# Split-precision query projection for the PEER layer (hi/lo f32r weights, smaller weight ring) and a restaggered final norm of the first token tile

A Trainium2 kernel in raw Bass, reviewed for correctness before it was run.

## The reference

~~~python
import math
import jax, jax.numpy as jnp
from jax import lax
import numpy as np
D_MODEL = 1024
BATCH = 1
SEQ = 512
DEPTH = 1
HEAD_DIM = 64
N_HEADS_TOTAL = D_MODEL // HEAD_DIM
A_HEADS = N_HEADS_TOTAL // 4
B_HEADS = 3 * N_HEADS_TOTAL // 8
C_HEADS = N_HEADS_TOTAL - A_HEADS - B_HEADS
C_KV_HEADS = 2
C_GROUP = C_HEADS // C_KV_HEADS
A_QK_DIM = HEAD_DIM // 2
A_V_DIM = HEAD_DIM
MOBA_BLOCK = 256
MOBA_TOPK = 3
MOBA_QCHUNK = 32
WINDOW = 128
DENSE_QBLOCK = 128
ALIBI_MAX = 8.0
A_Q_W = A_HEADS * 2 * A_QK_DIM
A_K_W = A_HEADS * 2 * A_QK_DIM
A_V_W = A_HEADS * A_V_DIM
B_W = B_HEADS * HEAD_DIM
C_Q_W = C_HEADS * HEAD_DIM
C_KV_W = C_KV_HEADS * HEAD_DIM
IN_WIDTH = A_Q_W + A_K_W + A_V_W + 3 * B_W + C_Q_W + 2 * C_KV_W
MIX_WIDTH = A_V_W + B_W + C_Q_W
PEER_HEADS = 8
PEER_NKEYS = 128
PEER_N = PEER_NKEYS * PEER_NKEYS
PEER_TOPK = 16
PEER_QDIM = 256
PEER_CHUNK = 128
N_MOD = 6
EPS = 1e-6
kernel_name = "hymba_diff_moba_swa_peer_adaln"
def rmsnorm(x, g):
    xf = x.astype(jnp.float32)
    y = xf * lax.rsqrt(jnp.mean(xf * xf, axis=-1, keepdims=True) + EPS)
    return (y * g.astype(jnp.float32)).astype(x.dtype)
def alibi_slopes():
    n = N_HEADS_TOTAL
    return 2.0 ** (-ALIBI_MAX * jnp.arange(1, n + 1, dtype=jnp.float32) / n)
def diff_attention(q, k, v, slopes, lam, lam_init, subln_g):
    B, S, H, _, dk = q.shape
    nq = S // DENSE_QBLOCK
    scale = dk ** -0.5
    pos_k = jnp.arange(S, dtype=jnp.float32)
    qb = q.reshape(B, nq, DENSE_QBLOCK, H, 2, dk).transpose(1, 0, 2, 3, 4, 5)
    def block(args):
        i, qi = args
        pos_q = (i * DENSE_QBLOCK + jnp.arange(DENSE_QBLOCK)).astype(jnp.float32)
        dist = pos_q[:, None] - pos_k[None, :]
        s = jnp.einsum('bqhmd,bshmd->bhmqs', qi, k).astype(jnp.float32) * scale
        s = jnp.where((dist >= 0)[None, None, None],
                      s - slopes[None, :, None, None, None] * dist[None, None, None], -jnp.inf)
        p = jax.nn.softmax(s, axis=-1)
        w = (p[:, :, 0] - lam * p[:, :, 1]).astype(v.dtype)
        return jnp.einsum('bhqs,bshd->bqhd', w, v)
    o = lax.map(block, (jnp.arange(nq), qb))
    o = o.transpose(1, 0, 2, 3, 4).reshape(B, S, H, -1)
    return rmsnorm(o, subln_g) * (1.0 - lam_init)
def moba_attention(q, k, v, slopes):
    B, S, H, d = q.shape
    L = MOBA_BLOCK
    nb = -(-S // L)
    Sp = nb * L
    pad = ((0, 0), (0, Sp - S), (0, 0), (0, 0))
    q = jnp.pad(q, pad)
    k = jnp.pad(k, pad)
    v = jnp.pad(v, pad)
    K = min(MOBA_TOPK, nb)
    nc = Sp // MOBA_QCHUNK
    scale = d ** -0.5
    kbh = k.reshape(B, nb, L, H, d).transpose(0, 3, 1, 2, 4)
    vbh = v.reshape(B, nb, L, H, d).transpose(0, 3, 1, 2, 4)
    kmean = jnp.mean(kbh.astype(jnp.float32), axis=3)
    gate = jnp.einsum('bshd,bhnd->bshn', q.astype(jnp.float32), kmean)
    q_blk = jnp.arange(Sp) // L
    past = jnp.arange(nb)[None, :] < q_blk[:, None]
    gate = jnp.where(past[None, :, None, :], gate, -jnp.inf)
    gsc, sel = lax.top_k(gate, K)
    valid = jnp.isfinite(gsc)
    b_idx = jnp.arange(B)[:, None, None, None]
    h_idx = jnp.arange(H)[None, None, :, None]
    offs = jnp.arange(L)
    KL = K * L
    def chunk(i):
        t0 = i * MOBA_QCHUNK
        qc = lax.dynamic_slice_in_dim(q, t0, MOBA_QCHUNK, axis=1)
        selc = lax.dynamic_slice_in_dim(sel, t0, MOBA_QCHUNK, axis=1)
        valc = lax.dynamic_slice_in_dim(valid, t0, MOBA_QCHUNK, axis=1)
        pos_q = (t0 + jnp.arange(MOBA_QCHUNK)).astype(jnp.float32)
        k_sel = kbh[b_idx, h_idx, selc]
        v_sel = vbh[b_idx, h_idx, selc]
        own = t0 // L
        k_own = lax.dynamic_index_in_dim(kbh, own, axis=2, keepdims=False)
        v_own = lax.dynamic_index_in_dim(vbh, own, axis=2, keepdims=False)
        s_sel = jnp.einsum('bqhd,bqhkld->bqhkl', qc, k_sel).astype(jnp.float32) * scale
        pos_sel = (selc[..., None] * L + offs).astype(jnp.float32)
        dist_sel = pos_q[None, :, None, None, None] - pos_sel
        s_sel = jnp.where(valc[..., None], s_sel - slopes[:, None, None] * dist_sel, -jnp.inf)
        pos_own = (own * L + offs).astype(jnp.float32)
        dist_own = pos_q[:, None] - pos_own[None, :]
        s_own = jnp.einsum('bqhd,bhld->bqhl', qc, k_own).astype(jnp.float32) * scale
        s_own = jnp.where((dist_own >= 0)[None, :, None, :],
                          s_own - slopes[:, None] * dist_own[None, :, None, :], -jnp.inf)
        s_all = jnp.concatenate([s_sel.reshape(B, MOBA_QCHUNK, H, KL), s_own], axis=-1)
        p = jax.nn.softmax(s_all, axis=-1).astype(v.dtype)
        p_sel = p[..., :KL].reshape(B, MOBA_QCHUNK, H, K, L)
        p_own = p[..., KL:]
        return (jnp.einsum('bqhkl,bqhkld->bqhd', p_sel, v_sel)
                + jnp.einsum('bqhl,bhld->bqhd', p_own, v_own))
    o = lax.map(chunk, jnp.arange(nc))
    return o.transpose(1, 0, 2, 3, 4).reshape(B, Sp, H, d)[:, :S]
def swa_sink_attention(q, k, v, slopes, sinks):
    B, S, Hq, d = q.shape
    W = WINDOW
    nb = S // W
    scale = d ** -0.5
    qb = q.reshape(B, nb, W, C_KV_HEADS, C_GROUP, d)
    def with_prev(t):
        tb = t.reshape(B, nb, W, C_KV_HEADS, d)
        prev = jnp.pad(tb, ((0, 0), (1, 0), (0, 0), (0, 0), (0, 0)))[:, :-1]
        return jnp.concatenate([prev, tb], axis=2)
    kb = with_prev(k)
    vb = with_prev(v)
    s = jnp.einsum('bnqhgd,bnkhd->bnhgqk', qb, kb).astype(jnp.float32) * scale
    qq = jnp.arange(W)
    kk = jnp.arange(2 * W)
    rel = (qq[:, None] + W - kk[None, :]).astype(jnp.float32)
    key_pos = jnp.arange(nb)[:, None] * W - W + kk[None, :]
    mask = (rel >= 0)[None] & (rel < W)[None] & (key_pos >= 0)[:, None, :]
    sl = slopes.reshape(C_KV_HEADS, C_GROUP)
    s = jnp.where(mask[None, :, None, None], s - sl[:, :, None, None] * rel, -jnp.inf)
    sink = jnp.broadcast_to(sinks.astype(jnp.float32).reshape(C_KV_HEADS, C_GROUP)[None, None, :, :, None, None],
                            s.shape[:-1] + (1,))
    p = jax.nn.softmax(jnp.concatenate([s, sink], axis=-1), axis=-1)[..., :-1].astype(v.dtype)
    o = jnp.einsum('bnhgqk,bnkhd->bnqhgd', p, vb)
    return o.reshape(B, S, Hq, d)
def mixer(h, w_in, w_out, lam, lam_init, subln_g, sinks):
    B, S, _ = h.shape
    proj = jnp.einsum('bsd,de->bse', h, w_in)
    cuts = np.cumsum([A_Q_W, A_K_W, A_V_W, B_W, B_W, B_W, C_Q_W, C_KV_W]).tolist()
    qa, ka, va, qb, kb, vb, qc, kc, vc = jnp.split(proj, cuts, axis=-1)
    slopes = alibi_slopes()
    sl_c = slopes[:C_HEADS]
    sl_a = slopes[C_HEADS:C_HEADS + A_HEADS]
    sl_b = slopes[C_HEADS + A_HEADS:]
    oa = diff_attention(qa.reshape(B, S, A_HEADS, 2, A_QK_DIM), ka.reshape(B, S, A_HEADS, 2, A_QK_DIM),
                        va.reshape(B, S, A_HEADS, A_V_DIM), sl_a, lam, lam_init, subln_g)
    ob = moba_attention(qb.reshape(B, S, B_HEADS, HEAD_DIM), kb.reshape(B, S, B_HEADS, HEAD_DIM),
                        vb.reshape(B, S, B_HEADS, HEAD_DIM), sl_b)
    oc = swa_sink_attention(qc.reshape(B, S, C_HEADS, HEAD_DIM), kc.reshape(B, S, C_KV_HEADS, HEAD_DIM),
                            vc.reshape(B, S, C_KV_HEADS, HEAD_DIM), sl_c, sinks)
    o = jnp.concatenate([oa.reshape(B, S, A_V_W), ob.reshape(B, S, B_W), oc.reshape(B, S, C_Q_W)], axis=-1)
    return jnp.einsum('bse,ed->bsd', o, w_out)
def peer_ffn(h, wq, sub_keys, u, v):
    B, S, D = h.shape
    T = B * S
    xs = h.reshape(T // PEER_CHUNK, PEER_CHUNK, D)
    def chunk(xc):
        q = jnp.einsum('td,de->te', xc, wq).reshape(PEER_CHUNK, PEER_HEADS, 2, PEER_QDIM // 2)
        s = jnp.einsum('thpd,hpnd->thpn', q, sub_keys).astype(jnp.float32)
        sv, si = lax.top_k(s, PEER_TOPK)
        cand = (sv[:, :, 0, :, None] + sv[:, :, 1, None, :]).reshape(PEER_CHUNK, PEER_HEADS, -1)
        cidx = (si[:, :, 0, :, None] * PEER_NKEYS + si[:, :, 1, None, :]).reshape(PEER_CHUNK, PEER_HEADS, -1)
        top, pos = lax.top_k(cand, PEER_TOPK)
        eidx = jnp.take_along_axis(cidx, pos, axis=-1)
        g = jax.nn.softmax(top, axis=-1)
        ue = u[eidx]
        ve = v[eidx]
        a = jax.nn.gelu(jnp.einsum('thkd,td->thk', ue, xc).astype(jnp.float32), approximate=False)
        return jnp.einsum('thk,thkd->td', (g * a).astype(ve.dtype), ve)
    return lax.map(chunk, xs).reshape(B, S, D)
def setup_inputs(seed: int = 0) -> dict:
    key = jax.random.key(seed)
    ks = jax.random.split(key, 20)
    f32 = jnp.float32
    D = D_MODEL
    def nrm(k, shape, scale):
        return jax.random.normal(k, shape, f32) * scale
    return {
        "x": nrm(ks[0], (BATCH, SEQ, D), 1.0),
        "c": nrm(ks[1], (BATCH, D), 1.0),
        "norm1_g": 1.0 + nrm(ks[2], (DEPTH, D), 0.02),
        "norm2_g": 1.0 + nrm(ks[3], (DEPTH, D), 0.02),
        "w_ada": nrm(ks[4], (DEPTH, D, N_MOD * D), 0.5 * D ** -0.5),
        "b_ada": nrm(ks[5], (DEPTH, N_MOD * D), 0.02),
        "w_in": nrm(ks[6], (DEPTH, D, IN_WIDTH), D ** -0.5),
        "w_out": nrm(ks[7], (DEPTH, MIX_WIDTH, D), MIX_WIDTH ** -0.5),
        "lam_q1": nrm(ks[8], (DEPTH, A_QK_DIM), 0.1),
        "lam_k1": nrm(ks[9], (DEPTH, A_QK_DIM), 0.1),
        "lam_q2": nrm(ks[10], (DEPTH, A_QK_DIM), 0.1),
        "lam_k2": nrm(ks[11], (DEPTH, A_QK_DIM), 0.1),
        "subln_g": 1.0 + nrm(ks[12], (DEPTH, A_V_DIM), 0.02),
        "sinks": nrm(ks[13], (DEPTH, C_HEADS), 0.5),
        "peer_wq": nrm(ks[14], (DEPTH, D, PEER_HEADS * PEER_QDIM), D ** -0.5),
        "peer_keys": nrm(ks[15], (DEPTH, PEER_HEADS, 2, PEER_NKEYS, PEER_QDIM // 2), (PEER_QDIM // 2) ** -0.5),
        "peer_u": nrm(ks[16], (DEPTH, PEER_N, D), D ** -0.5),
        "peer_v": nrm(ks[17], (DEPTH, PEER_N, D), (PEER_HEADS * PEER_TOPK) ** -0.5),
        "final_g": 1.0 + nrm(ks[18], (D,), 0.02),
    }
def reference(x, c, norm1_g, norm2_g, w_ada, b_ada, w_in, w_out, lam_q1, lam_k1, lam_q2, lam_k2,
              subln_g, sinks, peer_wq, peer_keys, peer_u, peer_v, final_g):
    cs = jax.nn.silu(c)
    for l in range(DEPTH):
        mod = jnp.einsum('bd,de->be', cs, w_ada[l]) + b_ada[l]
        sh1, sc1, g1, sh2, sc2, g2 = [m[:, None, :] for m in jnp.split(mod, N_MOD, axis=-1)]
        lam_init = 0.8 - 0.6 * math.exp(-0.3 * l)
        lam = (jnp.exp(jnp.sum(lam_q1[l].astype(jnp.float32) * lam_k1[l].astype(jnp.float32)))
               - jnp.exp(jnp.sum(lam_q2[l].astype(jnp.float32) * lam_k2[l].astype(jnp.float32))) + lam_init)
        h = rmsnorm(x, norm1_g[l]) * (1.0 + sc1) + sh1
        x = x + g1 * mixer(h, w_in[l], w_out[l], lam, lam_init, subln_g[l], sinks[l])
        h = rmsnorm(x, norm2_g[l]) * (1.0 + sc2) + sh2
        x = x + g2 * peer_ffn(h, peer_wq[l], peer_keys[l], peer_u[l], peer_v[l])
    return rmsnorm(x, final_g)
_drawn_inputs = setup_inputs
def setup_inputs(seed=0):
    import zlib
    import numpy as np
    out = dict(_drawn_inputs(seed))
    spreads = {}
    factors = {'norm1_g': 8.0,
     'norm2_g': 8.0,
     'b_ada': 3.997,
     'lam_q1': 64.0,
     'lam_k1': 64.0,
     'lam_q2': 6.187,
     'lam_k2': 8.0,
     'subln_g': 8.0,
     'sinks': 64.0,
     'peer_wq': 3.691,
     'peer_keys': 3.719,
     'peer_u': 4.102,
     'peer_v': 3.717,
     'final_g': 8.142}
    for name, (base, spread) in spreads.items():
        noise = np.random.default_rng([zlib.crc32(name.encode()), seed]).standard_normal(out[name].shape)
        drawn = base * np.exp(spread * noise) if base else spread * noise
        out[name] = __import__('jax').numpy.asarray(drawn.astype(out[name].dtype))
    for name, factor in factors.items():
        out[name] = (out[name] * factor).astype(out[name].dtype)
    return out
~~~

## The kernel before

This version passed the check below.

Parts that the change does not touch are left out, as marked.

~~~python
import numpy as np
import concourse.bass as bass
from concourse import mybir
from contextlib import ExitStack
P = 128
D, S = 1024, 512
KD = D // P
NT = S // P
HD = 64
NA, NB, NCH = 4, 6, 6
CG = NCH // 2
NHEADS = NA + NB + NCH
QK_TILES, V_COLS = 14, 768
IN_TILES = QK_TILES + V_COLS // P
PH, TOPK, NKEYS = 8, 16, 128
NCHUNK = NKEYS
GT = 1
DT = S - GT * P
GB = 32
RING = 6
AHEAD = 8
SPILL = 40
EARLY = SPILL + AHEAD
MAIN = NCHUNK - SPILL
EPS = 1e-6
LAM_INIT = 0.8 - 0.6
MASKED = -1e30
SLOPES = [2.0 ** (-8.0 * n / NHEADS) for n in range(1, NHEADS + 1)]
HEAD_ORDER = "ABCBACBCABCBACBC"
# ... lines 30 to 41 left out
def peer_block_kernel(nc, x, c_col, norm1_col, w_ada, b_ada, w_in, w_out, lam_vecs, subln_row, sinks_row,
                      norm2_row, wq, keys_t, peer_u, peer_v, u_t, final_row, out):
    f32, u32, f32r = mybir.dt.float32, mybir.dt.uint32, mybir.dt.float32r
    ALU, ACT, AX = mybir.AluOpType, mybir.ActivationFunctionType, mybir.AxisListType.X
    ctx = ExitStack()
    with ctx:
        def sb(name, shape, dt=f32):
            return ctx.enter_context(nc.sbuf_tensor(name, shape, dt))
        def sem(name):
            return ctx.enter_context(nc.semaphore(name))
# ... lines 52 to 60 left out
        qkT = at("qkT", 112, [P, QK_TILES, S])
        keys = at("keys", 140, [P, 2 * PH, NKEYS])
        a2_row = at("a2_row", 148, [P, D])
        sh2_row = at("sh2_row", 152, [P, D])
        v_sb = at("v_sb", 156, [P, NT, V_COLS])
        g1_row = at("g1_row", 168, [P, D])
        g2_row = at("g2_row", 172, [P, D])
        mod_acc = at("mod_acc", 176, [P, 2, 512])
        o_sb = at("o_sb", 180, [P, D])
        pT = at("pT", 104, [P, 2, S])
        oT = [at("oT0", 108, [P, 4, P]), at("oT1", 110, [P, 4, P])]
        a_act = at("a_act", 20, [P, AHEAD, DT])
        y0 = at("y0", 32, [P, D])
        g_in = at("g_in", 36, [P, 2, DT // GB, 4, GB])
        cols = at("cols", 36, [P, 3, DT])
        v_raw = at("v_raw", 48, [P, 2, D])
        h_hi = at("h_hi", 56, [P, KD, DT], f32r)
        h_lo = at("h_lo", 68, [P, KD, DT], f32r)
        u_raw = at("u_raw", 80, [P, 2, D])
        u_hi = at("u_hi", 88, [P, 2, D], f32r)
        u_lo = at("u_lo", 96, [P, 2, D], f32r)
        v_hi = at("v_hi", 112, [P, 2, D], f32r)
        v_lo = at("v_lo", 120, [P, 2, D], f32r)
        g_out = [at("g_out0", 112, [P, P, GB]), at("g_out1", 140, [P, P, GB])]
        hot_j = at("hot_j", 128, [P, 2, 4, P])
        hot_i = at("hot_i", 132, [P, 2, 4, P])
        w_f = at("w_f", 128, [P, DT])
        w_hi = at("w_hi", 130, [P, 2, DT], f32r)
        w_lo = at("w_lo", 133, [P, 2, DT], f32r)
        rows = [at(f"row{j}", k, [P, D]) for j, k in enumerate((104, 108, 140, 144, 148, 152, 156, 160,
                                                                     136, 164, 168, 176))]
# ... lines 92 to 111 left out
        MAPS = NA + NHEADS
# ... lines 113 to 145 left out
        qT = qkT[:, 8:11, :]
        bank = {n: ctx.enter_context(nc.psum_tensor("bank_" + n, [P, 512], f32))
                for n in ("S0", "S1", "S2", "T0", "T1", "O0", "O1", "G")}
        full = {n: sem("full_" + n) for n in bank}
        free = {n: sem("free_" + n) for n in bank}
        turn = {}
        fillings = dict.fromkeys(bank, 0)
        s_x, s_out = sem("x_loaded"), sem("out_stored")
        s_c, s_n1, s_lam, s_small = sem("c_loaded"), sem("norm1_loaded"), sem("lam_loaded"), sem("rows_loaded")
        s_ada = [sem("ada_loaded0"), sem("ada_loaded1")]
        s_win = [sem(f"w_loaded{j}") for j in range(8)]
        s_wout, s_keys, s_fin = sem("w_out_loaded"), sem("keys_loaded"), sem("final_loaded")
        s_wq = [sem(f"wq_loaded{j}") for j in range(6)]
        s_const = sem("constants_made")
        s_accd, s_modu, s_rows = sem("mod_summed"), sem("mod_used"), sem("mod_rows_ready")
        s_dv = sem("vector_steps")
        s_ce, s_ss, s_ms, s_std, s_xn = sem("exp_c"), sem("squares"), sem("mean_squares"), sem("std"), sem("xn_ready")
        s_rden = sem("denominators_inverted")
        s_lp, s_le = sem("lam_sums"), sem("lam_exps")
        s_nm, s_exp, s_es, s_comb = sem("nmax_ready"), sem("exp_done"), sem("sink_exp"), sem("probs_ready")
        s_pv = sem("pv_done")
        s_sso, s_so, s_o = sem("o_squares"), sem("o_std"), sem("o_ready")
        s_x1, s_h2 = sem("x1_ready"), sem("h2_ready")
        s_qTu, s_scu = sem("qT_used"), sem("scores_used")
        s_gd, s_ge, s_idx = sem("gate_shifted"), sem("gate_exp"), sem("experts_ready")
        s_got = [sem(f"row_got{j}") for j in range(2 * RING)]
        s_stg, s_clear = sem("staged"), sem("slots_cleared")
        s_dot, s_dgelu, s_wgt, s_acc = sem("row_dots"), sem("row_gelus"), sem("row_weights"), sem("row_sums")
        s_hhi, s_hlo = sem("h_hi_ready"), sem("h_lo_ready")
        s_u, s_v = [sem("u_loaded0"), sem("u_loaded1")], [sem("v_loaded0"), sem("v_loaded1")]
        s_uhi, s_ulo, s_vhi, s_vlo = sem("u_hi_ready"), sem("u_lo_ready"), sem("v_hi_ready"), sem("v_lo_ready")
# ... lines 177 to 183 left out
        gates = nc.dram_tensor("gates", [DT // GB, P, NCHUNK, GB], f32).ap()
        spill = nc.dram_tensor("spill", [SPILL, P, DT], f32).ap()
        y_bank = [[bank["S0"], bank["S1"]], [bank["S2"], bank["T0"]], [bank["T1"], bank["G"]]]
        def after(eng, s, n):
            if isinstance(n, int) and n < 1:
                return
            eng.wait_ge(s, n)
        def within(i, last=NCHUNK - 1):
            return not isinstance(i, int) or i <= last
        def chunk_loop(eng, body, turns=((0, 1), (1, 9), (9, 10), (10, 11), (11, 12), (12, 15), (15, 16))):
# ... lines 194 to 217 left out
        BEFORE = [[(0, 1), (1, 4), (4, 5)], [(6, 7)], [(8, 10), (10, 11)]]
# ... lines 219 to 241 left out
        JOBS = [(i, j) for i in range(NT) for j in range(NHEADS)]
# ... lines 243 to 245 left out
        ADA_ORDER = [1, 0, 2, 4, 3, 5]
        ADA_HALVES = [(s, b) for s in ADA_ORDER for b in range(2)]
        N = len(JOBS)
# ... lines 249 to 252 left out
        def _(pe):
# ... lines 254 to 264 left out
            for n in range(4):
                pe.wait_ge(s_accd, n + 1)
                for m in range(4):
# ... lines 268 to 270 left out
                    mm = pe.matmul(mcols[:, at:at + 1], b_half[0:1, n % 2, m * P:m * P + P], ones[0:1, 0:1],
                                   start=False, stop=True)
                mm.then_inc(full["G"] if n == 3 else s_modu, 1)
            for k in range(KD):
                b = f"T{k % 2}"
                ps = take(b, ("xT", k))
                for i in range(NT):
                    if k == 0:
                        pe.wait_ge(s_xn, i + 1)
                    mm = pe.transpose(ps[:, i * P:i * P + P], xn[:, i, k * P:k * P + P], ident[:, :])
                mm.then_inc(full[b], 1)
            def mod_row(n):
                ps = take("G", ("row", n))
                pe.wait_ge(s_accd, n + 1)
                pe.matmul(ps[:, :], ones[:, :], mod_acc[:, n % 2, :], start=True, stop=False)
                pe.matmul(ps[:, :], ones[0:1, :], b_half[0:1, n % 2, :], start=False, stop=True)\
                    .then_inc(full["G"], 1)
            for e in range(QK_TILES):
                b = f"S{e % 3}"
                ps = take(b, ("qk", e))
                pe.wait_ge(s_win[e % 8], 16 * (e // 8 + 1))
                for k in range(KD):
                    if e == 0:
                        emptied(("xT", k))
                    mm = pe.matmul(ps[:, :], ring_w[:, e % 8, k * P:k * P + P], hT[:, k, :],
                                   start=(k == 0), stop=(k == KD - 1))
                mm.then_inc(full[b], 1)
                if 2 <= e < 10:
                    mod_row(e + 2)
            for n in range(V_COLS // 256):
# ... lines 301 to 304 left out
                for i in range(NT):
                    b = f"O{i % 2}"
                    ps = take(b, ("v", n, i))
                    for k in range(KD):
                        mm = pe.matmul(ps[:, 0:256], hT[:, k, i * P:i * P + P], w[:, :, k, :],
                                       start=(k == 0), stop=(k == KD - 1))
                    mm.then_inc(full[b], 1)
            for e in range(QK_TILES - 3, QK_TILES):
                emptied(("qk", e))
            maps_done = [0]
            def scores(J):
                i, j = JOBS[J]
                kt = key_tiles(i, j)
                for m, (qt, kk, part, rows) in enumerate(plan[j][1]):
# ... lines 319 to 321 left out
                    pe.matmul(ps[:, 0:len(kt) * P], qkT[part:part + rows, qt, i * P:i * P + P],
                              qkT[part:part + rows, kk, kt[0] * P:(kt[-1] + 1) * P],
                              start=True, stop=True).then_inc(full[b], 1)
            def transpose_probs(J):
                i, j = JOBS[J]
# ... lines 327 to 332 left out
                for n, kt in enumerate(key_tiles(i, j)):
                    mm = pe.transpose(ps[:, n * P:n * P + P], Sb[:, first_map[J] % 8, n * P:n * P + P], ident[:, :])
                mm.then_inc(full[b], 1)
            def pv(J):
                i, j = JOBS[J]
# ... lines 338 to 345 left out
                for n, t in enumerate(kt):
                    mm = pe.matmul(ps[:, (j % 8) * HD:(j % 8) * HD + HD], pT[:, J % 2, n * P:n * P + P],
                                   v_sb[:, t, col:col + HD], start=(n == 0), stop=(n == len(kt) - 1))
                mm.then_inc(full[b] if j % 8 == 7 else s_pv, 1)
            def out_proj(i):
                for half in range(2):
# ... lines 352 to 354 left out
                    for n in range(4):
                        k = half * 4 + n
                        mm = pe.transpose(ps[:, n * P:n * P + P], o_sb[:, k * P:k * P + P], ident[:, :])
                    mm.then_inc(full[b], 1)
                if i == 0:
                    pe.wait_ge(s_wout, 16)
                emptied(("oT", i, 0))
                emptied(("oT", i, 1))
                for half, b in enumerate(("G", "T0")):
                    ps = take(b, ("y", i, half))
                    for k in range(KD):
                        mm = pe.matmul(ps[:, :], oT[k // 4][:, k % 4, :],
                                       w_outs[:, k, half * 512:half * 512 + 512],
                                       start=(k == 0), stop=(k == KD - 1))
                    mm.then_inc(full[b], 1)
            scores(0)
            for J in range(N + 6):
# ... lines 372 to 380 left out
            for k in range(KD):
                b = f"T{k % 2}"
                ps = take(b, ("h2T", k))
                for i in range(NT):
                    mm = pe.transpose(ps[:, i * P:i * P + P], h2[:, i, k * P:k * P + P], ident[:, :])
                mm.then_inc(full[b], 1)
            kb = ["T0", "T1", "O0", "O1"]
            def key_scores(e):
                emptied(("q", e))
                for i in range(NT):
                    ps = take(kb[i], ("sc", e // 4, i)) if e % 4 == 0 else bank[kb[i]]
                    mm = pe.matmul(ps[:, (e % 4) * P:(e % 4) * P + P], qT[:, e % 3, i * P:i * P + P], keys[:, e, :],
                                   start=True, stop=True)
                    if e % 4 == 3:
                        mm.then_inc(full[kb[i]], 1)
                if e % 4 != 3:
                    mm.then_inc(s_qTu, 1)
            for e in range(2 * PH):
                b = f"S{e % 3}"
                ps = take(b, ("q", e))
                pe.wait_ge(s_wq[e % 6], 16 * (e // 6 + 1))
                for k in range(KD):
                    if e == 0:
                        emptied(("h2T", k))
                    mm = pe.matmul(ps[:, :], ring_a[:, e % 6, k * P:k * P + P], hT[:, k, :],
                                   start=(k == 0), stop=(k == KD - 1))
                mm.then_inc(full[b], 1)
                if e == 0:
                    pe.wait_ge(s_keys, 16)
                if e >= 1:
                    key_scores(e - 1)
            key_scores(2 * PH - 1)
            def a_chunk(i, c, part=range(KD)):
                if not within(i):
                    return
                ps = bank[f"O{c % 2}"]
                if part[0] == 0:
                    after(pe, s_gelu, i - 1)
# ... lines 419 to 431 left out
            for k in range(KD):
                pe.wait_ge(s_hlo, k + 1)
                pe.wait_ge(s_hhi, k + 1)
            for tile in range(NT - GT):
                chunks_before(pe, BEFORE[tile], a_chunk)
                ps = take("G", ("cols", tile))
                pe.wait_ge(s_idx, tile + 1)
                for n, m in enumerate((key_f[:, tile + GT, 0, :], key_f[:, tile + GT, 1, :], gate[:, tile + GT, :])):
                    mm = pe.transpose(ps[:, n * P:n * P + P], m, ident[:, :])
                mm.then_inc(full["G"], 1)
                def block_gates(tb, parity, i, slot):
                    for b in range(GB // 4):
                        B = tb * (GB // 4) + b
# ... lines 445 to 471 left out
            chunk_loop(pe, both, ((0, 1), (1, 10), (10, 11), (11, 15), (15, 16)))
        def taken(eng, key):
            b, n = turn[key]
            eng.wait_ge(full[b], n)
            return bank[b]
        def emptied(eng, key):
# ... lines 478 to 492 left out
        def map_bufs_free(eng, m):
            if m >= 8:
                J = max(a for a in range(N) if first_map[a] <= m - 8)
                taken(eng, ("pT", J))
        @block.sync
        def _(sp):
# ... lines 499 to 508 left out
            def win(e):
                if e >= 8:
                    b, n = turn[("qk", e - 8)]
                    sp.wait_ge(full[b], n)
                sp.dma_start(ring_w[:, e % 8, :], w_in[e]).then_inc(s_win[e % 8], 16)
            sp.dma_start(x_sb[:, :, :], x[0].rearrange("(t p) d -> p t d", p=P)).then_inc(s_x, 16)
# ... lines 515 to 519 left out
                    ada(e)
            for e in range(8, IN_TILES):
                win(e)
                if e < 12:
                    ada(e)
            for i in (2, 3):
                b, n = turn[("v", 2, i)]
                sp.wait_ge(full[b], n)
            sp.dma_start(w_outs[:, :, :], w_out.rearrange("(k p) d -> p k d", p=P)).then_inc(s_wout, 16)
            sp.dma_start(keys[:, :, :], keys_t).then_inc(s_keys, 16)
            sp.wait_ge(s_accd, 12)
            for e in range(2 * PH):
                if e >= 6:
                    b, n = turn[("q", e - 6)]
                    sp.wait_ge(full[b], n)
                sp.dma_start(ring_a[:, e % 6, :], wq[e]).then_inc(s_wq[e % 6], 16)
            def load_u(i, c):
                if within(i):
                    after(sp, s_ulo, i - 1)
                    sp.dma_start(u_raw[:, c % 2, :], u_t[bass.ds(i, 1)].rearrange("o p d -> p (o d)"))\
                      .then_inc(s_u[c % 2], 16)
            def load_v(m, c, late):
                if within(m):
                    after(sp, s_vlo, m - 1)
                    sp.dma_start(v_raw[:, c % 2, :], peer_v[bass.ds(chunk_of(m, late) * P, P), :])\
                      .then_inc(s_v[c % 2], 16)
            def load_g(q, parity, late):
                if within(q, NCHUNK // 4 - 1):
                    after(sp, s_pw, 4 * (q - 1))
                    sp.dma_start(g_in[:, parity, :, :, :].rearrange("p b i t -> p b (i t)"),
# ... lines 550 to 555 left out
            for e in (13, 14, 15):
                b, n = turn[("q", e)]
                sp.wait_ge(full[b], n)
            load_u(0, 0)
            load_u(1, 1)
# ... lines 561 to 569 left out
            def loads(m, c, late, _):
                if isinstance(m, int) and m == MAIN:
                    sp.wait_ge(s_ulo, NCHUNK)
                    sp.dma_start(fin_row[:, :], final_row.partition_broadcast(P)).then_inc(s_fin, 16)
                load_v(m + 2, c, late)
# ... lines 575 to 584 left out
        def _(pool):
            pool.memset(ident[:, :], 0.0).then_inc(s_const, 1)
            pool.memset(ones[:, :], 1.0).then_inc(s_const, 1)
            pool.iota(ndist[:, :], [[1, S]], base=-(S - P), channel_multiplier=-1,
                      allow_small_or_imprecise_dtypes=True).then_inc(s_const, 1)
            pool.iota(iota16[:, :], [[1, TOPK]], base=0, channel_multiplier=0,
                      allow_small_or_imprecise_dtypes=True).then_inc(s_const, 1)
            pool.iota(iota_k[:, :], [[1, NKEYS]], base=0, channel_multiplier=0,
                      allow_small_or_imprecise_dtypes=True).then_inc(s_const, 1)
            pool.wait_ge(s_const, 5)
            pool.affine_select(out=ident[:, :], in_=ident[:, :], compare_op=ALU.not_equal, fill=1.0, base=0,
                               pattern=[[-1, P]], channel_multiplier=1).then_inc(s_const, 1)
            pool.affine_select(out=ndist[:, :], in_=ndist[:, :], compare_op=ALU.is_ge, fill=MASKED, base=S - P,
                               pattern=[[-1, S]], channel_multiplier=1).then_inc(s_const, 1)
            pool.wait_ge(s_const, 7)
            pool.affine_select(out=ndist_w[:, :], in_=ndist[:, 2 * P:4 * P], compare_op=ALU.is_ge, fill=MASKED,
                               base=-1, pattern=[[1, 2 * P]], channel_multiplier=-1).then_inc(s_const, 1)
            for k in range(KD):
                emptied(pool, ("h2T", k))
                pool.wait_ge(s_hhi, k + 1)
                pool.tensor_tensor(h_lo[:, k, :], hT[:, k, GT * P:S], h_hi[:, k, :].bitcast(f32), ALU.subtract)\
                    .then_inc(s_hlo, 1)
            def split_u(i, c):
                if not within(i):
                    return
                pool.wait_ge(s_uhi, i + 1)
                pool.tensor_tensor(u_lo[:, c % 2, :], u_raw[:, c % 2, :], u_hi[:, c % 2, :].bitcast(f32),
                                   ALU.subtract).then_inc(s_ulo, 1)
            split_u(0, 0)
            for tile in range(NT - GT):
                chunks_before(pool, BEFORE[tile], lambda i, c: split_u(i + 1, c + 1))
                gate_blocks(pool, tile, lambda tb, parity, i, slot: split_u(i + 1, parity + 1))
            def gather(n, c):
                if not within(n):
                    return
                place = place_of(n, c)
                if not isinstance(n, int) or n >= RING:
                    pool.wait_ge(s_dot, n + 1 - RING)
                    pool.sem_inc(s_clear, 1)
                    pool.wait_ge(s_acc, n + 1 - RING)
                    pool.sem_inc(s_clear, 1)
                pool.tensor_copy(stage[:, place:place + 1], eidx[:, bass.ds(n, 1)]).then_inc(s_stg, 1)
                pool.wait_ge(s_stg, n + 1)
                pool.sem_inc(s_clear, 1)
                for table, slot in ((peer_u, 2 * place), (peer_v, 2 * place + 1)):
                    pool.indirect_dma_start(rows[slot][:, :], None, table[:, :],
                                            bass.IndirectOffsetOnAxis(stage[:, place:place + 1], 0))\
                        .then_inc(s_got[slot], 16)
            pool.wait_ge(s_idx, NT)
            for parity in range(2):
                pool.wait_ge(s_gst[parity], 16 * (DT // GB // 2))
            for n in range(RING - 2):
                gather(n, n)
# ... lines 638 to 644 left out
        def _(act):
# ... lines 646 to 657 left out
            for i in range(NT):
                act.activation(xn[:, i, :], x_sb[:, i, :], ACT.Square, accum_out=ss[:, i:i + 1]).then_inc(s_ss, 1)
            act.wait_ge(s_ms, 1)
            act.activation(rstd[:, 0:NT], ss[:, 0:NT], ACT.Sqrt).then_inc(s_std, 1)
            emptied(act, "mod_cols")
            for k in range(KD):
# ... lines 664 to 666 left out
            for e in range(QK_TILES):
                ps = taken(act, ("qk", e))
                act.activation(qkT[:, e, :], ps[:, :], ACT.Copy).then_inc(freeing(("qk", e)), 1)
            def exps(J):
                i, j = JOBS[J]
# ... lines 672 to 681 left out
            def take_pT(J):
                n = len(key_tiles(*JOBS[J])) * P
                ps = taken(act, ("pT", J))
                if J >= 2:
                    pv_done(act, J - 2)
                act.activation(pT[:, J % 2, 0:n], ps[:, 0:n], ACT.Copy).then_inc(freeing(("pT", J)), 1)
            act.wait_ge(s_accd, 12)
            for J in range(N + 7):
                if J < N:
                    exps(J)
                if 2 <= J < N + 2:
                    take_pT(J - 2)
                if J >= 3 and (J - 3) % NHEADS == NHEADS - 1:
                    i = (J - 3) // NHEADS
                    act.wait_ge(s_sso, i + 1)
                    act.activation(sso[:, i, :, 1], sso[:, i, :, 0], ACT.Sqrt).then_inc(s_so, 1)
                if J >= 7 and (J - 7) % NHEADS == NHEADS - 1:
                    i = (J - 7) // NHEADS
                    act.wait_ge(s_ms, 2 + i)
                    act.activation(rstd[:, NT + i:NT + i + 1], ss[:, NT + i:NT + i + 1], ACT.Sqrt).then_inc(s_std, 1)
                if J >= 6 and (J - 6) % NHEADS == NHEADS - 1:
                    i = (J - 6) // NHEADS
                    for half in range(2):
                        ps = taken(act, ("oT", i, half))
                        if i >= 1 and half == 0:
                            taken(act, ("y", i - 1, 1))
                        act.activation(oT[half][:, :, :], ps[:, :].rearrange("p (a b) -> p a b", b=P),
                                       ACT.Copy).then_inc(freeing(("oT", i, half)), 1)
            for k in range(KD):
                ps = taken(act, ("h2T", k))
                act.activation(hT[:, k, :], ps[:, :], ACT.Copy).then_inc(freeing(("h2T", k)), 1)
                taken(act, ("y", NT - 1, 1))
                emptied(act, ("h2T", k))
                act.activation(h_hi[:, k, :], hT[:, k, GT * P:S], ACT.Copy).then_inc(s_hhi, 1)
            def take_scores(g):
                for i in range(NT):
                    ps = taken(act, ("sc", g, i))
                    n = g * NT + i
                    if n >= 8:
                        act.wait_ge(s_scu, n - 7)
                    act.activation(sc[:, n % 8, :], ps[:, :], ACT.Copy).then_inc(freeing(("sc", g, i)), 1)
            for e in range(2 * PH):
                ps = taken(act, ("q", e))
                if e >= 3:
                    last = e - 3
                    if last % 4 == 3:
                        taken(act, ("sc", last // 4, NT - 1))
                    else:
                        act.wait_ge(s_qTu, last + 1 - (last + 1) // 4)
                act.activation(qT[:, e % 3, :], ps[:, :], ACT.Copy).then_inc(freeing(("q", e)), 1)
                if e % 4 == 0 and e:
                    take_scores(e // 4 - 1)
            take_scores(3)
            def u_high(i, c):
                if not within(i):
                    return
                after(act, s_a, i - 1)
                act.wait_ge(s_u[c % 2], 16 * (over(i, c, 2) + 1))
                act.activation(u_hi[:, c % 2, :], u_raw[:, c % 2, :], ACT.Copy).then_inc(s_uhi, 1)
            def v_high(i, c):
                if not within(i):
                    return
                after(act, s_yv, i - 1)
                act.wait_ge(s_v[c % 2], 16 * (over(i, c, 2) + 1))
                act.activation(v_hi[:, c % 2, :], v_raw[:, c % 2, :], ACT.Copy).then_inc(s_vhi, 1)
            def gelu(i, slot, c):
                if not within(i):
# ... lines 749 to 771 left out
            for tile in range(NT - GT):
# ... lines 773 to 776 left out
                def take_gates(tb, parity, i, slot):
                    u_high(i + 1, parity + 1)
                    after(act, s_gst[parity], 16 * over(tb, parity, 2))
                    for b in range(GB // 4):
                        B = tb * (GB // 4) + b
# ... lines 782 to 807 left out
            def squares(i):
                act.activation(rows[0][:, :], x_sb[:, i, :], ACT.Square,
                               accum_out=ss[:, 2 * NT + i:2 * NT + i + 1]).then_inc(s_f2, 1)
            def std(n, lo, hi):
                act.wait_ge(s_fm, n + 1)
                act.activation(rstd[:, 2 * NT + lo:2 * NT + hi], ss[:, 2 * NT + lo:2 * NT + hi], ACT.Sqrt)\
                   .then_inc(s_fs, 1)
            def parts_and_tile(m, c, late, numbers):
                parts(m, c, late, numbers)
                if isinstance(m, int) and m == NCHUNK - AHEAD + 1:
                    act.wait_ge(s_x2, 1)
                    squares(0)
                    std(0, 0, GT)
            chunk_loop(act, parts_and_tile)
            for i in range(GT, NT):
                act.wait_ge(s_x2, 1 + 2 * (i - GT + 1))
                act.wait_ge(s_f2, i)
                squares(i)
            std(1, GT, NT)
        @block.vector
        def _(dve):
            def bcast(ap, shape):
                return ap.to_broadcast(shape)
            dve.wait_ge(s_ce, 1)
            done(dve, dve.tensor_scalar(c_tmp[:, :], c_tmp[:, :], 1.0, None, ALU.add), s_dv)
            done(dve, dve.reciprocal(c_tmp[:, :], c_tmp[:, :]), s_dv)
            done(dve, dve.tensor_tensor(c_silu[:, :], c_in[:, :], c_tmp[:, :], ALU.mult), s_dv)
            dve.wait_ge(s_lam, 16)
            done(dve, dve.tensor_tensor(lam_prod[:, :, :], lam_in[:, 0:4:2, :], lam_in[:, 1:4:2, :], ALU.mult), s_dv)
            dve.tensor_reduce(lam_s[:, 0:2], lam_prod[:, :, :], AX, ALU.add).then_inc(s_lp, 1)
            dve.wait_ge(s_le, 1)
            done(dve, dve.tensor_tensor(lam_s[:, 4:5], lam_s[:, 3:4], lam_s[:, 2:3], ALU.subtract), s_dv)
# ... lines 840 to 843 left out
            dve.wait_ge(s_ss, NT)
            dve.tensor_scalar(ss[:, 0:NT], ss[:, 0:NT], 1.0 / D, EPS, ALU.mult, ALU.add).then_inc(s_ms, 1)
            dve.wait_ge(s_std, 1)
            done(dve, dve.reciprocal(rstd[:, 0:NT], rstd[:, 0:NT]), s_dv)
# ... lines 848 to 892 left out
            def soft_in(J):
# ... lines 894 to 897 left out
                for m in range(first_map[J], first_map[J] + len(maps)):
                    ps = taken(dve, ("s", m))
                    map_bufs_free(dve, m)
                    dve.scalar_tensor_tensor(out=Sb[:, m % 8, 0:n], in0=nd, scalar=slope / scale, in1=ps[:, 0:n],
                                             op0=ALU.mult, op1=ALU.add).then_inc(freeing(("s", m)), 1)
                    emptied(dve, ("s", m))
                    done(dve, dve.tensor_reduce(mx[:, m:m + 1], Sb[:, m % 8, 0:n], AX, ALU.max), s_dv)
# ... lines 905 to 909 left out
            def post(J):
# ... lines 911 to 914 left out
                if kind == "A":
# ... lines 916 to 923 left out
                    dve.scalar_tensor_tensor(out=one, in0=two, scalar=r, in1=one,
                                             op0=ALU.mult, op1=ALU.add).then_inc(s_comb, 1)
                    return
                if kind == "C":
# ... lines 928 to 931 left out
            def heads_out(i):
# ... lines 933 to 947 left out
                done(dve, dve.tensor_reduce(sso[:, i, :, 0], sq, AX, ALU.add), s_dv)
                dve.tensor_scalar(sso[:, i, :, 0], sso[:, i, :, 0], 1.0 / HD, EPS, ALU.mult, ALU.add).then_inc(s_sso, 1)
                dve.wait_ge(s_so, i + 1)
                done(dve, dve.reciprocal(sso[:, i, :, 1], sso[:, i, :, 1]), s_dv)
# ... lines 952 to 955 left out
            def second_norm(i):
                r = slice(NT + i, NT + i + 1)
                done(dve, dve.tensor_tensor_reduce(out=flat, in0=x_sb[:, i, :], in1=x_sb[:, i, :], scale=1.0,
                                                   scalar=0.0, op0=ALU.mult, op1=ALU.add, accum_out=ss[:, r]), s_dv)
                dve.tensor_scalar(ss[:, r], ss[:, r], 1.0 / D, EPS, ALU.mult, ALU.add).then_inc(s_ms, 1)
                dve.wait_ge(s_std, 2 + i)
                done(dve, dve.reciprocal(rstd[:, r], rstd[:, r]), s_dv)
                done(dve, dve.scalar_tensor_tensor(out=h2[:, i, :], in0=x_sb[:, i, :], scalar=rstd[:, r],
                                                   in1=a2_row[:, :], op0=ALU.mult, op1=ALU.mult), s_dv)
                dve.tensor_tensor(h2[:, i, :], h2[:, i, :], sh2_row[:, :], ALU.add).then_inc(s_h2, 1)
            def add_mixer(i):
                for half in range(2):
# ... lines 968 to 1031 left out
            HK = PH * TOPK
# ... lines 1033 to 1064 left out
            for k in range(KD):
                dve.wait_ge(s_hlo, k + 1)
            for tile in range(NT - GT):
                decode(tile + GT)
# ... lines 1069 to 1074 left out
                def hot_first(tb, parity, i, slot):
                    for b in range(GB // 4):
                        B = tb * (GB // 4) + b
# ... lines 1078 to 1106 left out
            def row_sum(n, c):
# ... lines 1108 to 1114 left out
                dve.scalar_tensor_tensor(out=y0[:, :], in0=rows[2 * place + 1][:, :], scalar=wgt[:, q], in1=y0[:, :],
                                         op0=ALU.mult, op1=ALU.add).then_inc(s_acc, 1)
            def chunk(i, c, late, numbers):
                weigh(i, c, late)
                dve.wait_ge(s_vhi, i + 1)
                dve.tensor_tensor(v_lo[:, c % 2, :], v_raw[:, c % 2, :], v_hi[:, c % 2, :].bitcast(f32), ALU.subtract)\
                   .then_inc(s_vlo, 1)
                for n, g in numbers:
                    after(dve, s_dot, n)
                    place = place_of(n, g)
                    dve.wait_ge(s_got[2 * place], 16 * (over(n, g, RING) + 1))
                    dve.scalar_tensor_tensor(out=junk[:, :], in0=rows[2 * place][:, :], scalar=1.0, in1=h2[:, 0, :],
                                             op0=ALU.mult, op1=ALU.mult, accum_out=dots[:, g % 2:g % 2 + 1])\
                       .then_inc(s_dot, 1)
                    if not isinstance(n, int) or n:
                        row_sum(n - 1, g - 1 if g else 11)
                    if isinstance(n, int) and n == PH * TOPK - 1:
                        row_sum(n, g)
            last_y = rows[1][:, 0:512], rows[1][:, 512:1024]
            def last_norm(n, lo, hi):
                r = slice(2 * NT + lo, 2 * NT + hi)
                dve.wait_ge(s_f2, (NT - GT) * n + 1)
                done(dve, dve.tensor_scalar(ss[:, r], ss[:, r], 1.0 / D, EPS, ALU.mult, ALU.add), s_fm)
                dve.wait_ge(s_fs, n + 1)
                done(dve, dve.reciprocal(rstd[:, r], rstd[:, r]), s_dv)
                dve.wait_ge(s_fin, 16)
                for i in range(lo, hi):
                    dve.scalar_tensor_tensor(out=x_sb[:, i, :], in0=x_sb[:, i, :],
                                             scalar=rstd[:, 2 * NT + i:2 * NT + i + 1],
                                             in1=fin_row[:, :], op0=ALU.mult, op1=ALU.mult).then_inc(s_res, 1)
            def chunk_and_tile(m, c, late, numbers):
                if isinstance(m, int) and m == NCHUNK - AHEAD:
                    dve.wait_ge(s_acc, PH * TOPK)
                    done(dve, dve.tensor_tensor(y0[:, :], y0[:, :], g2_row[:, :], ALU.mult), s_dv)
                    dve.tensor_tensor(x_sb[:, 0, :], x_sb[:, 0, :], y0[:, :], ALU.add).then_inc(s_x2, 1)
                chunk(m, c, late, numbers)
                if isinstance(m, int) and m == NCHUNK - AHEAD + 1:
                    last_norm(0, 0, GT)
            chunk_loop(dve, chunk_and_tile)
            dve.wait_ge(s_yv, NCHUNK)
            for i in range(GT, NT):
                for half in range(2):
                    part = slice(512 * half, 512 * half + 512)
                    done(dve, dve.tensor_tensor(last_y[half], y_bank[i - GT][half][:, :], g2_row[:, part],
                                                ALU.mult), s_dv)
                    ins = dve.tensor_tensor(x_sb[:, i, part], x_sb[:, i, part], last_y[half], ALU.add)
                    ins.then_inc(s_x2, 1)
            last_norm(1, GT, NT)
def kernel(**inputs):
    import concourse.bacc as bacc
    from concourse.bass_utils import run_bass_kernel_spmd as run
    a = {n: np.asarray(v) for n, v in inputs.items()}
    qa, ka, va, qb, kb, vb, qc, kc, vc = np.split(
        np.arange(a["w_in"].shape[2]), np.cumsum([256, 256, 256, 384, 384, 384, 384, 128]))
    qc = qc.reshape(2, CG, HD).transpose(1, 0, 2).reshape(-1)
    order = np.concatenate([qa, ka, qb, kb, qc, kc, va, vb, vc])
    w_in = a["w_in"][0][:, order].reshape(KD, P, IN_TILES, P).transpose(2, 1, 0, 3).reshape(IN_TILES, P, D)
    w_out = a["w_out"][0].reshape(NHEADS, HD, D)[[head[-1] for head in head_plan()]].reshape(D, D)
    wq = a["peer_wq"][0].reshape(KD, P, 2 * PH, P).transpose(2, 1, 0, 3).reshape(2 * PH, P, D)
    data = {
        "x": a["x"], "c_col": a["c"].reshape(KD, P).T, "norm1_col": a["norm1_g"].reshape(KD, P).T,
        "w_ada": a["w_ada"][0], "b_ada": a["b_ada"], "w_in": w_in, "w_out": w_out,
        "lam_vecs": np.concatenate([a[n][0] for n in ("lam_q1", "lam_k1", "lam_q2", "lam_k2")]),
        "subln_row": a["subln_g"][0], "sinks_row": a["sinks"][0], "norm2_row": a["norm2_g"][0], "wq": wq,
        "keys_t": a["peer_keys"][0].transpose(3, 0, 1, 2).reshape(P, 2 * PH, NKEYS),
        "peer_u": a["peer_u"][0], "peer_v": a["peer_v"][0],
# ... lines 1181 to 1185 left out
    for name, v in data.items():
        v = np.ascontiguousarray(v)
        arrays["in_" + name] = v
        args.append(nc.dram_tensor("in_" + name, v.shape, mybir.dt.from_np(v.dtype), kind="ExternalInput").ap())
    args.append(nc.dram_tensor("out_0", (1, S, D), mybir.dt.float32, kind="ExternalOutput").ap())
# ... lines 1191 to 1193 left out
~~~

## The change

The query projection of the PEER layer ran entirely as fp32 matmuls. For token tiles 1 to 3 the change computes it as three f32r products, hi·hi, hi·lo and lo·hi, reusing the existing `h_hi`/`h_lo` split of the activations. ScalarE makes `wq_hi` and GpSimd makes `wq_lo`, while tile 0 stays in fp32. The weight ring shrinks from six slots to four to make room. The final norm of tile 0 is spread over several chunks at the end of the main loop, so that VectorE and ScalarE wait on each other less.

~~~diff
--- before.py
+++ after.py
@@ -75,8 +75,10 @@
         cols = at("cols", 36, [P, 3, DT])
         v_raw = at("v_raw", 48, [P, 2, D])
         h_hi = at("h_hi", 56, [P, KD, DT], f32r)
         h_lo = at("h_lo", 68, [P, KD, DT], f32r)
+        wq_hi = at("wq_hi", 96, [P, 2, D], f32r)
+        wq_lo = at("wq_lo", 104, [P, 2, D], f32r)
         u_raw = at("u_raw", 80, [P, 2, D])
         u_hi = at("u_hi", 88, [P, 2, D], f32r)
         u_lo = at("u_lo", 96, [P, 2, D], f32r)
         v_hi = at("v_hi", 112, [P, 2, D], f32r)
@@ -154,9 +156,10 @@
         s_c, s_n1, s_lam, s_small = sem("c_loaded"), sem("norm1_loaded"), sem("lam_loaded"), sem("rows_loaded")
         s_ada = [sem("ada_loaded0"), sem("ada_loaded1")]
         s_win = [sem(f"w_loaded{j}") for j in range(8)]
         s_wout, s_keys, s_fin = sem("w_out_loaded"), sem("keys_loaded"), sem("final_loaded")
-        s_wq = [sem(f"wq_loaded{j}") for j in range(6)]
+        s_wq = [sem(f"wq_loaded{j}") for j in range(4)]
+        s_qhi, s_qlo = sem("wq_hi_ready"), sem("wq_lo_ready")
         s_const = sem("constants_made")
         s_accd, s_modu, s_rows = sem("mod_summed"), sem("mod_used"), sem("mod_rows_ready")
         s_dv = sem("vector_steps")
         s_ce, s_ss, s_ms, s_std, s_xn = sem("exp_c"), sem("squares"), sem("mean_squares"), sem("std"), sem("xn_ready")
@@ -397,14 +400,25 @@
                     mm.then_inc(s_qTu, 1)
             for e in range(2 * PH):
                 b = f"S{e % 3}"
                 ps = take(b, ("q", e))
-                pe.wait_ge(s_wq[e % 6], 16 * (e // 6 + 1))
+                pe.wait_ge(s_wq[e % 4], 16 * (e // 4 + 1))
                 for k in range(KD):
                     if e == 0:
                         emptied(("h2T", k))
-                    mm = pe.matmul(ps[:, :], ring_a[:, e % 6, k * P:k * P + P], hT[:, k, :],
-                                   start=(k == 0), stop=(k == KD - 1))
+                    pe.matmul(ps[:, 0:GT * P], ring_a[:, e % 4, k * P:k * P + P], hT[:, k, 0:GT * P],
+                              start=(k == 0), stop=(k == KD - 1))
+                pe.wait_ge(s_qhi, e + 1)
+                pe.wait_ge(s_qlo, e + 1)
+                for k in range(KD):
+                    if e == 0:
+                        pe.wait_ge(s_hhi, k + 1)
+                        pe.wait_ge(s_hlo, k + 1)
+                    kk = slice(k * P, k * P + P)
+                    pe.matmul(ps[:, GT * P:S], wq_hi[:, e % 2, kk], h_hi[:, k, :], start=(k == 0), stop=False)
+                    pe.matmul(ps[:, GT * P:S], wq_hi[:, e % 2, kk], h_lo[:, k, :], start=False, stop=False)
+                    mm = pe.matmul(ps[:, GT * P:S], wq_lo[:, e % 2, kk], h_hi[:, k, :],
+                                   start=False, stop=(k == KD - 1))
                 mm.then_inc(full[b], 1)
                 if e == 0:
                     pe.wait_ge(s_keys, 16)
                 if e >= 1:
@@ -528,12 +542,12 @@
             sp.dma_start(w_outs[:, :, :], w_out.rearrange("(k p) d -> p k d", p=P)).then_inc(s_wout, 16)
             sp.dma_start(keys[:, :, :], keys_t).then_inc(s_keys, 16)
             sp.wait_ge(s_accd, 12)
             for e in range(2 * PH):
-                if e >= 6:
-                    b, n = turn[("q", e - 6)]
+                if e >= 4:
+                    b, n = turn[("q", e - 4)]
                     sp.wait_ge(full[b], n)
-                sp.dma_start(ring_a[:, e % 6, :], wq[e]).then_inc(s_wq[e % 6], 16)
+                sp.dma_start(ring_a[:, e % 4, :], wq[e]).then_inc(s_wq[e % 4], 16)
             def load_u(i, c):
                 if within(i):
                     after(sp, s_ulo, i - 1)
                     sp.dma_start(u_raw[:, c % 2, :], u_t[bass.ds(i, 1)].rearrange("o p d -> p (o d)"))\
@@ -598,13 +612,24 @@
                                pattern=[[-1, S]], channel_multiplier=1).then_inc(s_const, 1)
             pool.wait_ge(s_const, 7)
             pool.affine_select(out=ndist_w[:, :], in_=ndist[:, 2 * P:4 * P], compare_op=ALU.is_ge, fill=MASKED,
                                base=-1, pattern=[[1, 2 * P]], channel_multiplier=-1).then_inc(s_const, 1)
+            def wq_low(e):
+                pool.wait_ge(s_qhi, e + 1)
+                if e >= 2:
+                    b, n = turn[("q", e - 2)]
+                    pool.wait_ge(full[b], n)
+                pool.tensor_tensor(wq_lo[:, e % 2, :], ring_a[:, e % 4, :], wq_hi[:, e % 2, :].bitcast(f32),
+                                   ALU.subtract).then_inc(s_qlo, 1)
             for k in range(KD):
                 emptied(pool, ("h2T", k))
                 pool.wait_ge(s_hhi, k + 1)
                 pool.tensor_tensor(h_lo[:, k, :], hT[:, k, GT * P:S], h_hi[:, k, :].bitcast(f32), ALU.subtract)\
                     .then_inc(s_hlo, 1)
+                if k in (1, 3):
+                    wq_low(k // 2)
+            for e in range(2, 2 * PH):
+                wq_low(e)
             def split_u(i, c):
                 if not within(i):
                     return
                 pool.wait_ge(s_uhi, i + 1)
@@ -706,8 +731,15 @@
                         if i >= 1 and half == 0:
                             taken(act, ("y", i - 1, 1))
                         act.activation(oT[half][:, :, :], ps[:, :].rearrange("p (a b) -> p a b", b=P),
                                        ACT.Copy).then_inc(freeing(("oT", i, half)), 1)
+            def wq_high(e):
+                if e >= 2:
+                    taken(act, ("q", e - 2))
+                act.wait_ge(s_wq[e % 4], 16 * (e // 4 + 1))
+                act.activation(wq_hi[:, e % 2, :], ring_a[:, e % 4, :], ACT.Copy).then_inc(s_qhi, 1)
+            wq_high(0)
+            wq_high(1)
             for k in range(KD):
                 ps = taken(act, ("h2T", k))
                 act.activation(hT[:, k, :], ps[:, :], ACT.Copy).then_inc(freeing(("h2T", k)), 1)
                 taken(act, ("y", NT - 1, 1))
@@ -728,8 +760,10 @@
                         taken(act, ("sc", last // 4, NT - 1))
                     else:
                         act.wait_ge(s_qTu, last + 1 - (last + 1) // 4)
                 act.activation(qT[:, e % 3, :], ps[:, :], ACT.Copy).then_inc(freeing(("q", e)), 1)
+                if e + 2 < 2 * PH:
+                    wq_high(e + 2)
                 if e % 4 == 0 and e:
                     take_scores(e // 4 - 1)
             take_scores(3)
             def u_high(i, c):
@@ -816,8 +850,9 @@
                 parts(m, c, late, numbers)
                 if isinstance(m, int) and m == NCHUNK - AHEAD + 1:
                     act.wait_ge(s_x2, 1)
                     squares(0)
+                if isinstance(m, int) and m == NCHUNK - AHEAD + 3:
                     std(0, 0, GT)
             chunk_loop(act, parts_and_tile)
             for i in range(GT, NT):
                 act.wait_ge(s_x2, 1 + 2 * (i - GT + 1))
@@ -1130,12 +1165,14 @@
                         row_sum(n - 1, g - 1 if g else 11)
                     if isinstance(n, int) and n == PH * TOPK - 1:
                         row_sum(n, g)
             last_y = rows[1][:, 0:512], rows[1][:, 512:1024]
+            def mean_squares(n, lo, hi):
+                r = slice(2 * NT + lo, 2 * NT + hi)
+                dve.wait_ge(s_f2, (NT - GT) * n + 1)
+                dve.tensor_scalar(ss[:, r], ss[:, r], 1.0 / D, EPS, ALU.mult, ALU.add).then_inc(s_fm, 1)
             def last_norm(n, lo, hi):
                 r = slice(2 * NT + lo, 2 * NT + hi)
-                dve.wait_ge(s_f2, (NT - GT) * n + 1)
-                done(dve, dve.tensor_scalar(ss[:, r], ss[:, r], 1.0 / D, EPS, ALU.mult, ALU.add), s_fm)
                 dve.wait_ge(s_fs, n + 1)
                 done(dve, dve.reciprocal(rstd[:, r], rstd[:, r]), s_dv)
                 dve.wait_ge(s_fin, 16)
                 for i in range(lo, hi):
@@ -1147,9 +1184,11 @@
                     dve.wait_ge(s_acc, PH * TOPK)
                     done(dve, dve.tensor_tensor(y0[:, :], y0[:, :], g2_row[:, :], ALU.mult), s_dv)
                     dve.tensor_tensor(x_sb[:, 0, :], x_sb[:, 0, :], y0[:, :], ALU.add).then_inc(s_x2, 1)
                 chunk(m, c, late, numbers)
-                if isinstance(m, int) and m == NCHUNK - AHEAD + 1:
+                if isinstance(m, int) and m == NCHUNK - AHEAD + 2:
+                    mean_squares(0, 0, GT)
+                if isinstance(m, int) and m == NCHUNK - AHEAD + 5:
                     last_norm(0, 0, GT)
             chunk_loop(dve, chunk_and_tile)
             dve.wait_ge(s_yv, NCHUNK)
             for i in range(GT, NT):
@@ -1158,8 +1197,9 @@
                     done(dve, dve.tensor_tensor(last_y[half], y_bank[i - GT][half][:, :], g2_row[:, part],
                                                 ALU.mult), s_dv)
                     ins = dve.tensor_tensor(x_sb[:, i, part], x_sb[:, i, part], last_y[half], ALU.add)
                     ins.then_inc(s_x2, 1)
+            mean_squares(1, GT, NT)
             last_norm(1, GT, NT)
 def kernel(**inputs):
     import concourse.bacc as bacc
     from concourse.bass_utils import run_bass_kernel_spmd as run
~~~

## The check

The check is the build for the chip, then a run in the instruction-level simulator with its race detector on. The run must end, and the outputs must be finite and agree with the reference within bounds. The ways it can end:

A. it passes
B. a data race: two accesses to the same memory (SBUF, PSUM or DRAM) that nothing orders, a PSUM bank conflict among them
C. a semaphore race: a wait that different increments can meet, or an increment or clear that is not ordered with a wait and can change what the wait sees
D. deadlock or hang: instructions wait on each other for ever, whether the build finds the cycle, the simulator stops, or the run times out
E. NaN or inf turns up in an output or on the way
F. wrong values: finite, but they differ from the reference by more than the check allows
G. a read of memory that was never written or still holds another tile's data, or an access out of bounds
H. the build refuses the kernel: no space, an operand or instruction that the hardware rules do not allow, or a check of the builder such as low-precision accumulation
I. the chip stops the program with an error

## The review, before the run

**Addresses.** `wq_hi` occupies KiB 96–104. `u_raw` at 80 and the old six-slot count put the six weight slots of `ring_a` at 80–104, so `wq_hi` covers its dropped slots 4 and 5. `wq_lo` occupies 104–112, over `pT` (104–108) and `oT` (108–112), and later under `rows[0]` and `rows[1]`.

**`wq_lo` over `pT`/`oT`.** Pool first writes it at k=1, after `pool.wait_ge(s_hhi, 2)`. ScalarE increments `s_hhi` only after `taken(act, ("y", NT - 1, 1))`, which is PE's last read of `oT`. The `pv` reads come earlier in PE order. Safe.

**`wq_hi` first write.** ScalarE passed `act.wait_ge(s_accd, 12)` before the attention loop. That is the same condition under which sp used to fill slots 4 and 5. Safe.

**Ring reuse.** sp reloads a slot after `("q", e - 4)` is full. PE's group e-4 waited for `s_qhi` and `s_qlo` ≥ e-3, so all three readers (PE, ScalarE, Pool) are finished. Each `s_wq[e % 4]` gets four increments of 16, never two in flight, and waits use `16 * (e // 4 + 1)`.

**Hi/lo double buffers.**
- `wq_high(e)` waits for q(e-2), so PE has read that half. PE had waited for `s_qlo` ≥ e-1, so Pool has read it too.
- `wq_low(e)` waits for `s_qhi` ≥ e+1 and q(e-2). Pool's read of `ring_a` follows the DMA through `s_qhi`.

**Reuse afterwards.**
- `load_u` waits for q13, q14 and q15.
- `u_lo` (96–104) is written after `s_uhi`, which ScalarE raises after taking q15.
- The gathers into `rows[0]` and `rows[1]` wait for `s_idx` ≥ NT, which is after q15.

**Deadlock in the q loop.** q(e) needs `wq_high(e)`, issued in ScalarE iteration e-2 after q(e-2) and before that iteration's `take_scores`. At e=4, `wq_high(6)` needs DMA 6, which needs q2; `take_scores(0)` then needs `key_scores(3)`, issued after q4. At e=12, `wq_high(14)` precedes `take_scores(2)`, whose `s_scu` waits need only earlier score tiles. At the start, `wq_high(0)` and `wq_high(1)` need only DMAs. No cycle.

**PSUM.** Columns 0–127 finish all eight k before `start=True` opens 128–511 in the same bank. As the Trainium skill's PSUM page states, that start clears written-bits rather than data, and the first group adds nothing more. All 512 columns are written before the `qT` copy. `key_scores` already puts several groups in one bank.

**Types.** Both operands of the new products are f32r, written as f32r by `activation` and `tensor_tensor`, as in the u path. N=384 fits one bank.

**Numerics.** Only lo·lo and the rounding of lo are dropped, which is near fp32 level. Scores of a few hundred would move by roughly 1e-4, a small change in softmax weights. A flip near rank 16 normally carries little weight.

**Final norm.** Turn 15 covers m=120–127 as Python ints, so 122, 123 and 125 all occur.
- VectorE raises `s_x2` at 120, and ScalarE squares after 121.
- VectorE raises `s_fm` after 122, and ScalarE raises `s_fs` after 123.
- VectorE normalises after 125.

The old handshake at 121 shows the two engines need nothing further ahead of each other. `mean_squares` drops its self-wait, but the next reader of `ss` is ScalarE behind `s_fm`. For n=1 the counts are `s_f2`=4, `s_fm`=2 and `s_fs`=2.

**Least trusted.** KiB 104–112 during the q loop deserves the least trust. The allocations and the VectorE top-k code are partly hidden, and a scratch tensor there would race with Pool's `wq_lo` writes. The visible `hot_*`, `w_*`, `g_out`, `cols` and `qT` do not touch it. Second is sp's hidden tail: a store of tile 0 that waits on `s_res` before the load of v chunk 125 would now hang, although a store after the loop is likelier.

Chances: A 74%, B 11%, C 1%, D 5%, E 1%, F 4%, G 2%, H 2%, I 0%.
Forecast: A.

## The result

The version passed the check.

## Which parts matter

Each of these was run through the same check:

- the change without its part at lines 401 to 406 (from `pe.wait_ge(s_wq[e % 6], 16 * (e // 6 + 1))`) of the kernel before: was refused by the build ("IndexError: list index out of range /   line 1220, in kernel: peer_block_kernel(nc, *args) /   line 255, in peer_block_kernel: @block.tensor")

## Why

The version passed the build, the simulator run and the race detector. The places below carried the most risk. The slips named are not run.

**One completion signal stands for three readers.** Ring slot `e % 4` is read by PE (`ring_a[:, e % 4, k * P:k * P + P]`), by ScalarE in `wq_high` and by GpSimd in `wq_low`. The load still waits only on `turn[("q", e - 4)]`, a PE signal. That is enough because PE runs `pe.wait_ge(s_qhi, e + 1)` and `pe.wait_ge(s_qlo, e + 1)` before the products that raise `full[b]`. Without those waits PE could read halves not yet written, and a reload could overwrite a slot that GpSimd still reads. The same chain frees the two-deep halves: `wq_high` and `wq_low` wait for q(e-2), which implies that GpSimd finished e-2 as well.

**Counts.** Sixteen loads over four semaphores give four increments of 16 each. The waits are `16 * (e // 4 + 1)`, at most 64. Load e is issued only after PE has waited for load e-4, so two loads never share a semaphore in flight. `s_qhi` and `s_qlo` reach 16, the last value PE waits for.

**Order of issue.** On GpSimd, `wq_low(0)` and `wq_low(1)` sit inside the `h_lo` loop, and `wq_low(2)` comes after it. `wq_low(2)` waits for q(0), and PE's q(0) waits for `s_hlo` up to 8. Had `wq_low(2)` stood inside that loop, before its last `h_lo`, GpSimd would wait for PE while PE waited for an `h_lo` later in GpSimd's order. On ScalarE, `wq_high(e + 2)` precedes `take_scores` and needs q(e), which ScalarE has just taken, and load e+2, which waits at most for q(e-2).

**Memory shared over time.** `wq_lo` lies at 104–112. Its second half covers `oT` at 108–112. `wq_low(1)` runs at k=3, after `pool.wait_ge(s_hhi, 4)`, and ScalarE raises `s_hhi` only after `taken(act, ("y", NT - 1, 1))`, when PE has finished with `oT`. Placed before the loop, `wq_low(1)` would rest on `s_qhi`, and through it on ScalarE's earlier `act.wait_ge(s_ms, 2 + i)` for the last tile; the link from there to the output projection runs through `add_mixer`, most of which is left out above.

**PSUM.** Two groups share one bank: columns 0–127 in fp32, then 128–511 in f32r. The Trainium skill's "PSUM — Partial Sum Buffer" page says a starting matmul clears the written-bits of the bank in the quadrants it writes, and leaves the data. The first group finishes all eight k before the second starts, so it loses nothing. Put into one k loop, the second group's start at k=0 would clear the first group's bits, and the first group's k=1 matmul would overwrite instead of add.

**Final norm.** VectorE raises `s_fm` at `NCHUNK - AHEAD + 2`, ScalarE waits for it at +3 and raises `s_fs`, and VectorE waits for that at +5. Each wait names a step with a smaller offset on the other engine. If `last_norm(0, 0, GT)` stood before `mean_squares(0, 0, GT)`, VectorE would wait for `s_fs` while ScalarE waited for an `s_fm` later in VectorE's order.

**What the part run shows.** With the PE lines put back, `s_wq[e % 6]` indexes a list of four, so e=4 is out of range and the build stops with the IndexError. It shows that the ring size must change on PE together with the semaphore list. It says nothing about the two new waits, the PSUM order or the final norm.

**Not settled.** The declaration of `ring_a`, the body of `chunk_loop` and some of SP's tail are left out above, so the slots' addresses and the last turn's numbering are inferred. The margin by which the values agree is not shown.

## On a chip

The pass leaves open how closely f32r products on silicon match the simulated ones, on which the hi/lo sum depends; nothing shown covers that. It also leaves open whether the change is faster: by the Trainium skill's "SBUF — State Buffer" page, GpSimd work that reads SBUF, as `wq_low` does, contends with VectorE instructions that have two SBUF inputs or run in a 2-port mode.

## The review in hindsight

The forecast was right. The deciding step was "PE's group e-4 waited for `s_qhi` and `s_qlo` ≥ e-3, so all three readers (PE, ScalarE, Pool) are finished": it checked that the one semaphore SP waits on still covers the two readers the change added. The deadlock trace and the order of the two PSUM groups were also worked out from the printed lines.

The two doubts named last, a scratch tensor at 104–112 and a store in SP's tail before a later load, concerned lines left out above. The pass, with the race detector on, shows no such failure.

One small weakness is that the place of the six weight slots of `ring_a` "at 80–104" was inferred from the slot count and the neighbours, then used as fact. No printed line states it.

## What to carry to other kernels

When a buffer gains readers on other engines, check that the signal freeing it still implies all of them. Here PE's waits on `s_qhi` and `s_qlo` let one PE signal cover three engines. When a ring changes size, change the loads, the waits, the divisors and the semaphore list together; the run with PE left at `e % 6` was refused by the build. When two accumulation groups share a PSUM bank and quadrants, and each opens with a start, finish the first before the second starts.
